# A change to a kernel

A Trainium2 kernel in Tile for eight cores. Each change is traced through the code before it is run; then its result is given, and at the end why.

## The inputs

From the reference program:

~~~python
D_MODEL = 2048
BATCH = 1
SEQ = 256
DEPTH = 1
CHUNK = 64
Q_BLOCK = 128
MEM_LEN = 256
EPS = 1e-6
CONV_WIDTH = 1024
SHORT_CONV_K = 3
DIFF_HEADS = 8
DIFF_QK_DIM = 64
DIFF_V_DIM = 2 * DIFF_QK_DIM
DIFF_QK_WIDTH = DIFF_HEADS * 2 * DIFF_QK_DIM
DIFF_WIDTH = DIFF_HEADS * DIFF_V_DIM
CROSS_HEADS = 4
CROSS_HEAD_DIM = 256
CROSS_WIDTH = CROSS_HEADS * CROSS_HEAD_DIM
N_BRANCH = 3
D_FF = 5632
FFN_CONV_K = 3
IN_SPLITS = (CONV_WIDTH, CONV_WIDTH, CONV_WIDTH, DIFF_QK_WIDTH, DIFF_QK_WIDTH, DIFF_WIDTH, CROSS_WIDTH)
IN_WIDTH = sum(IN_SPLITS)
IN_OFFSETS = tuple(int(o) for o in np.cumsum(IN_SPLITS)[:-1])
kernel_name = "hybrid_gated_conv_diffattn_memxattn_block"
_drawn_inputs = setup_float32
def setup_float32(seed: int = 0) -> dict:
    key = jax.random.key(0)
    ks = jax.random.split(key, 26)
    def nrm(k, shape, scale):
        return jax.random.normal(k, shape, jnp.float32) * scale
    def gain(k, shape):
        return 1.0 + 0.05 * jax.random.normal(k, shape, jnp.float32)
    L, D = DEPTH, D_MODEL
    return {
        "x": nrm(ks[0], (BATCH, SEQ, D), 1.0),
        "mem": nrm(ks[1], (BATCH, MEM_LEN, D), 1.0),
        "g_mix_pre": gain(ks[2], (L, D)),
        "w_in": nrm(ks[3], (L, D, IN_WIDTH), D ** -0.5),
        "w_gate": nrm(ks[4], (L, D, N_BRANCH * D), D ** -0.5),
        "b_gate": nrm(ks[5], (L, N_BRANCH * D), 0.02),
        "conv_w": nrm(ks[6], (L, SHORT_CONV_K, CONV_WIDTH), SHORT_CONV_K ** -0.5),
        "w_conv_out": nrm(ks[7], (L, CONV_WIDTH, D), CONV_WIDTH ** -0.5),
        "lambda_q1": nrm(ks[8], (L, DIFF_QK_DIM), 0.1),
        "lambda_k1": nrm(ks[9], (L, DIFF_QK_DIM), 0.1),
        "lambda_q2": nrm(ks[10], (L, DIFF_QK_DIM), 0.1),
        "lambda_k2": nrm(ks[11], (L, DIFF_QK_DIM), 0.1),
        "g_diff_sub": gain(ks[12], (L, DIFF_V_DIM)),
        "w_diff_out": nrm(ks[13], (L, DIFF_WIDTH, D), DIFF_WIDTH ** -0.5),
        "g_mem": gain(ks[14], (L, D)),
        "w_mem_kv": nrm(ks[15], (L, D, 2 * CROSS_WIDTH), D ** -0.5),
        "w_cross_out": nrm(ks[16], (L, CROSS_WIDTH, D), CROSS_WIDTH ** -0.5),
        "w_o": nrm(ks[17], (L, D, D), D ** -0.5),
        "g_mix_post": gain(ks[18], (L, D)),
        "g_ffn_pre": gain(ks[19], (L, D)),
        "w_up": nrm(ks[20], (L, D, 2 * D_FF), D ** -0.5),
        "ffn_conv_w": nrm(ks[21], (L, FFN_CONV_K, 2 * D_FF), FFN_CONV_K ** -0.5),
        "w_down": nrm(ks[22], (L, D_FF, D), D_FF ** -0.5),
        "g_ffn_post": gain(ks[23], (L, D)),
    }
def setup_float32(seed=0):
    import zlib
    import numpy as np
    out = dict(_drawn_inputs(seed))
    spreads = {}
    factors = {'b_gate': 8.0, 'lambda_k1': 8.0, 'lambda_q2': 8.0, 'g_mem': 8.0}
    for name, (base, spread) in spreads.items():
        noise = np.random.default_rng([zlib.crc32(name.encode()), seed]).standard_normal(out[name].shape)
        drawn = base * np.exp(spread * noise) if base else spread * noise
        out[name] = __import__('jax').numpy.asarray(drawn.astype(out[name].dtype))
    for name, factor in factors.items():
        out[name] = (out[name] * factor).astype(out[name].dtype)
    return out
def setup_inputs():
    return {k: jnp.asarray(v).astype(jnp.bfloat16) for k, v in setup_float32(0).items()}
~~~

## The kernel

This version passes the check below.

~~~python
from contextlib import ExitStack
from concourse import bass, mybir
from concourse.libnrt import PhysicalAddress, get_dma_mask_from_physical, logical_to_physical_core_id
from concourse.masks import make_identity
BF = mybir.dt.bfloat16
F32 = mybir.dt.float32
ACT = mybir.ActivationFunctionType
ALU = mybir.AluOpType
AX = mybir.AxisListType
GROUPS = [list(range(8))]
EPS = 1e-6
def input_shard_spec():
    ax = ("core_a", "core_b", "hbm")
    return {
        "conv_w": (None, None, ax),
        "w_conv_out": (None, None, ax),
        "w_diff_out": (None, None, ax),
        "w_cross_out": (None, None, ax),
        "w_o": (None, None, ax),
        "w_down": (None, None, ax),
        "g_ffn_post": (None, ax),
    }
def kernel(tc, ins, outs):
    nc = tc.nc
    V, S, G, T, SY = nc.vector, nc.scalar, nc.gpsimd, nc.tensor, nc.sync
    es = ExitStack()
    es.enter_context(tc.manual_schedule(engines={mybir.EngineType.PE, mybir.EngineType.DVE, mybir.EngineType.Activation, mybir.EngineType.Pool}))
    P = es.enter_context(tc.tile_pool(name="persist", bufs=1))
    PS = es.enter_context(tc.tile_pool(name="ps", bufs=8, space=bass.MemoryType.PSUM))
    def psum(dtype=F32):
        n = 512 if dtype == F32 else 1024
        return PS.tile([128, n], dtype, tag="ps", name="ps")
    def tt(out, a, b, op, eng=None):
        return (eng or V).tensor_tensor(out=out, in0=a, in1=b, op=op)
    def ts(out, a, s1, s2, op0, op1=None):
        if op1 is None:
            return V.tensor_scalar(out=out, in0=a, scalar1=s1, scalar2=None, op0=op0)
        return V.tensor_scalar(out=out, in0=a, scalar1=s1, scalar2=s2, op0=op0, op1=op1)
    def stt(out, a, s, b, op0, op1):
        return V.scalar_tensor_tensor(out=out, in0=a, scalar=s, in1=b, op0=op0, op1=op1)
    def act(out, a, f, **kw):
        return S.activation(out=out, in_=a, func=f, **kw)
    pid = SY.partition_id()
    pair_col = pid * 128 + (pid % 2) * 896
    GX = P.tile([128, 40, 256], BF, name="GX")
    Gt = GX[:, 0:24, :].rearrange("p (b r) f -> p b r f", b=3)
    Mt = GX[:, 24:40, :].rearrange("p (r h) (j f) -> p r h j f", h=2, j=2)
    G01 = GX[:, 0:32, :].rearrange("p (g h r) (c f) -> p g h r c f", g=2, h=2, c=2)
    G4 = GX[:, 32:40, :].rearrange("p a b -> p (a b)").rearrange("p (h r f) -> p h r f", h=2, r=8)
    def ga(b, r, h):
        return G4[:, h, r, :] if b == 4 else G01[:, b // 2, h, r, b % 2, :]
    Zt = P.tile([128, 8, 2, 2, 128], BF, name="Zt")
    Sx = P.tile([128, 2, 256], F32, name="Sx")
    STG = P.tile([128, 2, 8, 1], F32, name="STG")
    STB = P.tile([128, 8, 4], F32, name="STB")
    w_out = [P.tile([128, 8, 256], BF, name=f"wout{i}") for i in range(3)]
    w_o = P.tile([128, 16, 256], BF, name="wo")
    w_up = [P.tile([128, 8, 1408], BF, name="wup0"), None]
    xg2 = P.tile([128, 16, 256], BF, name="xg2")
    PT = P.tile([128, 128], F32, name="PT")
    PRa = P.tile([16, 128], BF, name="PRa")
    PRm = P.tile([32, 128], BF, name="PRm")
    PRb = P.tile([64, 128], BF, name="PRb")
    idb = P.tile([128, 128], BF, name="idb")
    idf = P.tile([128, 128], F32, name="idf")
    onesf = P.tile([128, 128], F32, name="onesf")
    onesb = P.tile([128, 128], BF, name="onesb")
    rbc = P.tile([128, 256], F32, name="rbc")
    rA = P.tile([128, 2, 128], BF, name="rA")
    r2 = P.tile([128, 2, 128], F32, name="r2")
    rT = P.tile([128, 2], F32, name="rT")
    half = P.tile([128, 8], F32, name="halfc")
    xoT = P.tile([128, 2, 256], BF, name="xoT")
    xo = P.tile([128, 2, 256], BF, name="xo")
    gpost = P.tile([128, 256], BF, name="gpost")
    gates = P.tile([128, 6, 256], BF, name="gates")
    mT = P.tile([128, 2, 2, 128], BF, name="mT")
    zb = P.tile([128, 2, 2, 128], BF, name="zb")
    lam4 = P.tile([128, 4, 64], BF, name="lam4")
    qz = P.tile([128, 2, 256], BF, name="qz")
    kT = P.tile([128, 256], BF, name="kT")
    XV = P.tile([128, 256], BF, name="XV")
    xq = P.tile([128, 256], BF, name="xq")
    kc = P.tile([128, 256], BF, name="kc")
    XM = P.tile([128, 256], BF, name="XM")
    ccn = P.tile([128, 256], BF, name="ccn")
    cvn = P.tile([128, 256], BF, name="cvn")
    ecm = tc.tile_pool(name="early", bufs=1)
    E = ecm.__enter__()
    w_pr = [E.tile([128, 16, 256], BF, name=f"wpr{i}") for i in range(3)]
    w_cb = E.tile([128, 16, 128], BF, name="wcb")
    R = [E.tile([128, 2, 256], BF, name=f"rp{i}") for i in range(4)]
    w_g = [E.tile([128, 16, 256], BF, name=f"wg{i}") for i in range(3)]
    xt = E.tile([128, 2, 2048], BF, tag="xt", name="xt")
    xg = E.tile([128, 16, 256], BF, name="xg")
    memT = E.tile([128, 16, 256], BF, name="memT")
    xv = ins["x"][0].rearrange("(t p) d -> p t d", p=128)
    inflight = []
    params = []
    win = [6.0]
    SYNC = mybir.DependencyInfo(mybir.DependencyClass.Sync, mybir.DependencyReason.DATA)
    def wload(out, in_, cost):
        ins_ = SY.dma_start(out=out, in_=in_)
        tot = cost
        for prev, c in reversed(inflight):
            if tot + c > win[0]:
                tc.add_manual_dep(ins_.ins, prev, SYNC, reason="bounded prefetch")
                break
            tot += c
        inflight.append((ins_.ins.name, cost))
        for _ in range(2):
            if params:
                params.pop(0)()
    def load_x(eng, t, lo, hi):
        eng.dma_start(out=xt[:, t, lo:hi], in_=xv[:, t, lo:hi])
    def load_row(eng, dst, n):
        eng.dma_start(out=dst, in_=ins[n][0].rearrange("(a b) -> a b", b=128))
    def load_pair(i):
        src_, off = ((ins["w_in"], 3072), (ins["w_in"], 5120), (ins["w_mem_kv"], 0), (ins["w_in"], 1024))[i]
        src = src_[0].rearrange("(k p) c -> p k c", p=128)[:, :, bass.ds(pair_col + off, 256)]
        for q in range(2):
            wload(w_pr[i][:, q * 8:q * 8 + 8], src[:, q * 8:q * 8 + 8], 1.58)
    def load_cb():
        src = ins["w_in"][0].rearrange("(k p) c -> p k c", p=128)[:, :, bass.ds(pid * 128, 128)]
        for q in range(2):
            wload(w_cb[:, q * 8:q * 8 + 8], src[:, q * 8:q * 8 + 8], 1.46)
    def load_gate(i):
        src = ins["w_gate"][0].rearrange("(k p) c -> p k c", p=128)[:, :, bass.ds(pid * 256 + i * 2048, 256)]
        for q in range(2):
            wload(w_g[i][:, q * 8:q * 8 + 8], src[:, q * 8:q * 8 + 8], 1.58)
    R_MIX, R_MEM, R_FFN, R_BG, R_CW, R_SUB, R_GO, R_FG, R_FV, R_FH, R_GF = 0, 16, 32, 64, 70, 73, 74, 76, 91, 106, 109
    load_x(SY, 0, 0, 512)
    load_x(S, 1, 0, 512)
    load_row(SY, PRa[:], "g_mix_pre")
    load_x(S, 1, 512, 1024)
    load_x(SY, 0, 512, 1024)
    load_x(S, 1, 1024, 2048)
    load_x(SY, 0, 1024, 2048)
    make_identity(nc, idb[:])
    V.memset(PRb[:], 0.0)
    V.memset(onesf[:], 1.0)
    make_identity(nc, idf[:])
    G.memset(half[:], -0.5)
    V.memset(onesb[:], 1.0)
    V.memset(qz[64:128, 0, :], 0.0)
    V.memset(qz[0:64, 1, :], 0.0)
    B0 = 64
    fcw = ins["ffn_conv_w"][0].rearrange("t (h c) -> t h c", h=2)
    def prow(r, n, src):
        SY.dma_start(out=PRb[r - B0:r - B0 + n, :], in_=src)
    def fold(src):
        return src.rearrange("(a b) -> a b", b=128)
    mem = E.tile([128, 2, 2048], BF, name="mem")
    w_pr.append(E.tile([128, 16, 256], BF, tag="xt", name="wpr3"))
    mv_ = ins["mem"][0].rearrange("(t p) d -> p t d", p=128)
    load_pair(0)
    load_row(SY, PRm[0:16], "g_mem")
    load_row(SY, PRm[16:32], "g_ffn_pre")
    win[0] = 4.2
    load_gate(0)
    for i, n in enumerate(("lambda_q1", "lambda_k1", "lambda_q2", "lambda_k2")):
        SY.dma_start(out=lam4[:, i, :], in_=ins[n][0].partition_broadcast(128))
    for t in range(2):
        wload(mem[:, t, :], mv_[:, t, :], 1.57)
    params += [lambda i=i: prow(R_BG + 2 * i, 2, fold(ins["b_gate"][0][bass.ds(pid * 256 + i * 2048, 256)])) for i in range(3)]
    params.append(lambda: prow(R_SUB, 1, ins["g_diff_sub"][:, :]))
    params.append(lambda: prow(R_CW, 3, ins["conv_w"][0]))
    params.append(lambda: prow(R_GO, 2, fold(ins["g_mix_post"][0][bass.ds(pid * 256, 256)])))
    params.append(lambda: prow(R_GF, 2, fold(ins["g_ffn_pre"][0][bass.ds(pid * 256, 256)])))
    for r, h in ((R_FG, 0), (R_FV, 1)):
        for t in range(3):
            params.append(lambda r=r, h=h, t=t: prow(r + 5 * t, 5, fold(fcw[t, h, bass.ds(pid * 704, 640)])))
    for h in range(2):
        params.append(lambda h=h: SY.dma_start(out=PRb[R_FH - B0:R_FH - B0 + 3, h * 64:h * 64 + 64], in_=fcw[:, h, bass.ds(pid * 704 + 640, 64)]))
    load_pair(1)
    load_pair(2)
    load_pair(3)
    load_cb()
    load_gate(1)
    SY.dma_start(out=xo[:], in_=xv[:, :, bass.ds(pid * 256, 256)])
    load_gate(2)
    for i, n in ((1, "w_diff_out"), (2, "w_cross_out"), (0, "w_conv_out")):
        wload(w_out[i][:], ins[n][0].rearrange("(k p) c -> p k c", p=128), 1.58)
    wov = ins["w_o"][0].rearrange("(k p) c -> p k c", p=128)
    win[0] = 3.6
    for q in range(2):
        wload(w_o[:, q * 8:q * 8 + 8], wov[:, q * 8:q * 8 + 8], 1.58)
    SY.dma_start(out=gpost[:], in_=ins["g_ffn_post"][0].partition_broadcast(128))
    upv = ins["w_up"][0].rearrange("(k p) c -> p k c", p=128)
    def load_up(kk):
        ks = slice(kk * 4, kk * 4 + 4)
        kl = slice(kk % 2 * 4, kk % 2 * 4 + 4)
        for q in range(2):
            kq, sq = slice(kl.start + 2 * q, kl.start + 2 * q + 2), slice(ks.start + 2 * q, ks.start + 2 * q + 2)
            for lo, n, off, c in ((0, 704, 0, 1.08), (768, 640, 5632, 0.98)):
                wload(w_up[kk // 2][:, kq, lo:lo + n], upv[:, sq, bass.ds(pid * 704 + off, n)], c)
        wload(w_up[kk // 2][:, kl, 704:768], upv[:, ks, bass.ds(pid * 704 + 5632 + 640, 64)], 0.37)
    win[0] = 3.6
    load_up(0)
    load_up(1)
    c1cm = tc.collective(replica_groups=GROUPS, sems=14, shared_outs=[GX[:], Zt[:], Sx[:], STG[:], STB[:], qz[:], kT[:], XV[:], xq[:], kc[:], XM[:], ccn[:], cvn[:]])
    c1 = c1cm.__enter__()
    def send(cc, sem, pieces, to=range(8)):
        n_eng = 16 // len(to)
        for arm in tc.SwitchCoreId([mybir.EngineType.Pool], n=256):
            me = arm.logical % 8
            base = arm.logical - me
            phys = [logical_to_physical_core_id(base + r, arm.node_id_4 & 1, trn_type="TRN2") for r in range(8)]
            taken, tr = 0, []
            reach = {d: get_dma_mask_from_physical(phys[me], phys[d]) for d in (me ^ t for t in to)}
            for d in sorted(reach, key=lambda d: bin(reach[d]).count("1")):
                free = reach[d] & ~taken
                mask = sum(1 << e for e in [e for e in range(16) if free >> e & 1][:n_eng])
                taken |= mask
                pa = PhysicalAddress.from_phys(phys[d])
                mine = [(src, bass.Dst(dst, rid=pa.rid, pnc=pa.pnc, write_sem=cc.sems[sem].sem)) for src, dst in pieces(me, d)]
                if len(mine) == 1:
                    tr.append(bass.RemoteDMATransfer(dma_engine_mask=mask, srcs=[mine[0][0]], dsts=[mine[0][1]], alu_op=0))
                else:
                    tr.append(bass.RemoteDMATransfer(dma_engine_mask=mask, pieces=[([bass.Src(s_)], [d_]) for s_, d_ in mine], alu_op=0))
            cc.remote_dma_fused(tr)
        return 16
    def allgather(cc, dst, src, sem, acq):
        inc = send(cc, sem, lambda me, d: [(src, dst(me))])
        cc.wait_inc(cc.sems[sem], inc, acquire=[acq])
    def col(r):
        return PT[:, r:r + 1]
    def stats(src, name):
        ss = E.tile([128, 2, 2], F32, name=f"ss{name}")
        def part(h, eng):
            for t in range(2):
                junk = E.tile([128, 1024], BF, tag=f"junk{eng}", name="junk")
                v = src[:, t, h * 1024:(h + 1) * 1024]
                if eng == 0:
                    act(junk[:], v, ACT.Square, accum_out=ss[:, t, h:h + 1])
                else:
                    V.scalar_tensor_tensor(out=junk[:], in0=v, scalar=1.0, in1=v, op0=ALU.mult, op1=ALU.mult, accum_out=ss[:, t, h:h + 1])
        def fin(rc):
            s1 = E.tile([128, 2], F32, name=f"s1{name}")
            ms = P.tile([128, 2], F32, name=f"ms{name}")
            tt(s1[:], ss[:, :, 0], ss[:, :, 1], ALU.add)
            ts(ms[:], s1[:], 1.0 / 2048, EPS, ALU.mult, ALU.add)
            tt(rc, ms[:], half[:, 0:2], ALU.pow, eng=G)
            return ms
        return part, fin
    def bcast(dst, c, n):
        dg = E.tile([128, 2, 128], F32, tag="diag", name="diag")
        for t in range(2):
            ts(dg[:, t, :], idf[:], c[:, t:t + 1], None, ALU.mult)
        p = psum()
        for t in range(2):
            T.matmul(p[:, t * 128:(t + 1) * 128], lhsT=onesf[:], rhs=dg[:, t, :], start=True, stop=True)
        act(dst, p[:, 0:256], ACT.Copy)
    def transpose_in(src, dst, grow, k4, dve):
        p = psum(BF)
        for j in range(4):
            k = k4 * 4 + j
            for t in range(2):
                T.transpose(p[:, j * 256 + t * 128:j * 256 + t * 128 + 128], src[:, t, k * 128:(k + 1) * 128], idb[:])
        for j in range(4):
            k = k4 * 4 + j
            pj = p[:, j * 256:(j + 1) * 256]
            if dve:
                ts(dst[:, k, :], pj, col(grow + k), None, ALU.mult)
            else:
                act(dst[:, k, :], pj, ACT.Copy, scale=col(grow + k))
        return p
    def proj(w, src, p, cols=slice(0, 128)):
        for k in range(16):
            T.matmul(p, lhsT=w[:, k, cols], rhs=src[:, k, :], start=(k == 0), stop=(k == 15))
    S.preload_act_table(ACT.Exp)
    warm = psum()
    for _ in range(24):
        T.matmul(warm[:, 0:128], lhsT=idb[:], rhs=idb[:], start=True, stop=True)
    ptp = psum(BF)
    T.transpose(ptp[:, 0:16], PRa[:], idb[0:16, 0:16])
    V.tensor_copy(out=PT[:, 0:16], in_=ptp[:, 0:16])
    xpart, xfin = stats(xt, "x")
    pxt = [transpose_in(xt, xg, R_MIX, k4, k4 % 2 == 0) for k4 in range(2)]
    xpart(0, 0)
    pxt += [transpose_in(xt, xg, R_MIX, k4, k4 % 2 == 0) for k4 in range(2, 4)]
    xpart(1, 1)
    msx = xfin(rT[:])
    def evac2(k4):
        for j in range(4):
            k = k4 * 4 + j
            if k4 % 2 == 0:
                ts(xg2[:, k, :], pxt[k4][:, j * 256:(j + 1) * 256], col(R_FFN + k), None, ALU.mult)
            else:
                act(xg2[:, k, :], pxt[k4][:, j * 256:(j + 1) * 256], ACT.Copy, scale=col(R_FFN + k))
    vv = E.tile([128, 2, 128], BF, name="vv")
    pd = E.tile([128, 2, 2, 256], BF, name="pd")
    G.memset(pd[:], 0.0)
    def pair_mm(i, src):
        ps2 = psum()
        for c in range(2):
            proj(w_pr[i], src, ps2[:, c * 256:(c + 1) * 256], slice(c * 128, c * 128 + 128))
        return ps2
    def pair_send(i, ps2, rb, dsts, acq):
        tt(R[i][:], ps2[:].rearrange("p (c f) -> p c f", c=2), rb[:].unsqueeze(1).broadcast_to([128, 2, 256]), ALU.mult)
        inc = send(c1, 10 + i, lambda me, d: dsts(me % 2, R[i][:, d % 2]), to=[0, 1])
        c1.wait_inc(c1.sems[10 + i], inc, acquire=acq)
    pp = pair_mm(0, xg)
    bcast(rbc[:], rT, "r")
    ptp = psum(BF)
    T.transpose(ptp[:, 0:32], PRm[:], idb[0:32, 0:32])
    pair_send(0, pp, rbc, lambda kind, r: [(r[0:64], qz[0:64, 0]), (r[64:128], qz[64:128, 1])] if kind == 0 else [(r, kT[:])], [qz[:], kT[:]])
    V.tensor_copy(out=PT[:, 16:48], in_=ptp[:, 0:32])
    for k4 in range(4):
        evac2(k4)
    hb = P.tile([128, 6], F32, name="hb")
    ggo = P.tile([128, 2], F32, name="ggo")
    go5 = P.tile([128, 2], F32, name="go5")
    def gate_mm(b, q, ps2):
        for j in range(2):
            for k in range(q * 8, q * 8 + 8):
                T.matmul(ps2[:, j * 256:(j + 1) * 256], lhsT=w_g[b][:, k, j * 128:(j + 1) * 128], rhs=xg[:, k, :],
                         start=(k == 0 and j == 0), stop=(k == 15), skip_group_check=True)
    def gate_ev(b, ps2):
        for j in range(2):
            gt = E.tile([128, 256], F32, tag="gt", bufs=2, name="gt")
            tt(gt[:], ps2[:, j * 256:(j + 1) * 256], rbc[:], ALU.mult)
            act(gates[:, b * 2 + j, :], gt[:], ACT.Tanh, scale=0.5, bias=hb[:, b * 2 + j:b * 2 + j + 1])
    pg0 = psum()
    gate_mm(0, 0, pg0)
    gate_mm(0, 1, pg0)
    mpart, mfin = stats(mem, "m")
    mpart(1, 0)
    mpart(0, 1)
    rM = E.tile([128, 2], F32, name="rM")
    rmb = E.tile([128, 256], F32, name="rmb")
    mfin(rM[:])
    pscore = []
    for t2 in range(2):
        nk = 128 * (t2 + 1)
        p = psum()
        pv = p.rearrange("p (c k) -> p c k", c=2)
        for c2_ in range(2):
            T.matmul(pv[:, c2_, 0:nk], lhsT=qz[:, c2_, t2 * 128:(t2 + 1) * 128], rhs=kT[:, 0:nk], start=True, stop=True)
        pscore.append(pv)
    lp = E.tile([128, 2, 64], F32, name="lp")
    ls = E.tile([128, 2], F32, name="ls")
    le = E.tile([128, 2], F32, name="le")
    nlam = E.tile([128, 1], F32, name="nlam")
    mx = E.tile([128, 2, 2], F32, name="mx")
    nb = E.tile([128, 2, 2], F32, name="nb")
    sm = E.tile([128, 2, 2], F32, name="sm")
    rs = E.tile([128, 2, 2], F32, name="rs")
    aa = E.tile([128, 2, 256], BF, name="aa")
    aT = E.tile([128, 2, 256], BF, name="aT")
    for t in range(2):
        nk = 128 * (t + 1)
        pv = pscore[t]
        for hh in range(2):
            n = nk - 64 + 64 * hh
            hs = slice(hh * 64, hh * 64 + 64)
            V.tensor_reduce(out=mx[hs, t, :], in_=pv[hs, :, 0:n], axis=AX.X, op=ALU.max)
        ts(nb[:, t, :], mx[:, t, :], -0.125, None, ALU.mult)
        for hh in range(2):
            n = nk - 64 + 64 * hh
            hs = slice(hh * 64, hh * 64 + 64)
            for c in range(2):
                act(pd[hs, t, c, 0:n], pv[hs, c, 0:n], ACT.Exp, scale=0.125, bias=nb[hs, t, c:c + 1], accum_out=sm[hs, t, c:c + 1])
    for k4 in (0, 1, 2, 3):
        transpose_in(mem, memT, R_MEM, k4, k4 != 3)
    dgm = E.tile([128, 2, 128], F32, tag="diag", name="dgm")
    for t in range(2):
        ts(dgm[:, t, :], idf[:], rM[:, t:t + 1], None, ALU.mult)
    pp = pair_mm(1, xg)
    pair_send(1, pp, rbc, lambda kind, r: [(r, XV[:] if kind == 0 else xq[:])], [XV[:], xq[:]])
    for i in range(2):
        tt(lp[:, i, :], lam4[:, 2 * i, :], lam4[:, 2 * i + 1, :], ALU.mult)
    V.tensor_reduce(out=ls[:], in_=lp[:], axis=AX.X, op=ALU.add)
    act(le[:], ls[:], ACT.Exp)
    tt(nlam[:], le[:, 1:2], le[:, 0:1], ALU.subtract)
    ts(nlam[:], nlam[:], -0.2, None, ALU.add)
    for t in range(2):
        nk = 128 * (t + 1)
        V.reciprocal(out=rs[:, t, :], in_=sm[:, t, :])
        tt(rs[:, t, 1:2], rs[:, t, 1:2], nlam[:], ALU.mult)
        ta = E.tile([128, 256], F32, tag="gt", bufs=2, name="ta")
        ts(ta[:, 0:nk], pd[:, t, 1, 0:nk], rs[:, t, 1:2], None, ALU.mult)
        stt(aa[:, t, 0:nk], pd[:, t, 0, 0:nk], rs[:, t, 0:1], ta[:, 0:nk], ALU.mult, ALU.add)
    vc = E.tile([128, 2, 128], BF, name="vc")
    def token_major(dst, src):
        p = psum(BF)
        for t in range(2):
            T.transpose(p[:, t * 128:(t + 1) * 128], src[:, t * 128:(t + 1) * 128], idb[:])
        act(dst.rearrange("p a b -> p (a b)"), p[:, 0:256], ACT.Copy)
    so = E.tile([128, 2], F32, name="so")
    ro = E.tile([128, 2], F32, name="ro")
    jk = E.tile([128, 128], BF, name="jk")
    on = E.tile([128, 2, 128], BF, name="on")
    pm = psum()
    proj(w_pr[2], memT, pm[:, 0:256], slice(0, 128))
    pq = psum()
    for t in range(2):
        T.matmul(pq[:, t * 128:(t + 1) * 128], lhsT=onesf[:], rhs=dgm[:, t, :], start=True, stop=True)
    act(rmb[:], pq[:, 0:256], ACT.Copy)
    proj(w_pr[2], memT, pm[:, 256:512], slice(128, 256))
    pair_send(2, pm, rmb, lambda kind, r: [(r, kc[:] if kind == 0 else XM[:])], [kc[:], XM[:]])
    p2 = psum(BF)
    T.transpose(p2[:, 0:128], aa[:, 0, 0:128], idb[:])
    for kb in range(2):
        T.transpose(p2[:, 128 + kb * 128:256 + kb * 128], aa[:, 1, kb * 128:(kb + 1) * 128], idb[:])
    V.tensor_copy(out=aT[:, 0, :], in_=p2[:, 0:256])
    V.tensor_copy(out=aT[:, 1, 128:256], in_=p2[:, 256:384])
    ptp = psum(BF)
    T.transpose(ptp[:, 0:64], PRb[:], idb[0:64, 0:64])
    V.tensor_copy(out=PT[:, 64:128], in_=ptp[:, 0:64])
    ts(hb[:], PT[:, R_BG:R_BG + 6], 0.5, None, ALU.mult)
    ts(go5[:], PT[:, R_GO:R_GO + 2], 0.5, None, ALU.mult)
    tt(ggo[:], go5[:], PT[:, R_GF:R_GF + 2], ALU.mult)
    gate_ev(0, pg0)
    token_major(vv, XV)
    pp = psum()
    proj(w_pr[3], xg, pp[:, 0:256], slice(0, 128))
    pso = psum()
    for t in range(2):
        for kb in range(t + 1):
            T.matmul(pso[:, t * 128:(t + 1) * 128], lhsT=aT[:, kb, t * 128:(t + 1) * 128], rhs=vv[:, kb, :], start=(kb == 0), stop=(kb == t))
    for t in range(2):
        act(jk[:], pso[:, t * 128:(t + 1) * 128], ACT.Square, accum_out=so[:, t:t + 1])
    ts(so[:], so[:], 1.0 / 128, EPS, ALU.mult, ALU.add)
    tt(ro[:], so[:], half[:, 0:2], ALU.pow, eng=G)
    for t in range(2):
        ts(on[:, t, :], pso[:, t * 128:(t + 1) * 128], ro[:, t:t + 1], 0.8, ALU.mult, ALU.mult)
    cbn = E.tile([128, 256], BF, name="cbn")
    pcb = psum()
    proj(w_cb, xg, pcb[:, 0:256])
    tt(cbn[:], pcb[:, 0:256], rbc[:], ALU.mult)
    So = E.tile([128, 2, 256], F32, name="So")
    p = psum()
    for t2 in range(2):
        T.matmul(p[:, t2 * 256:(t2 + 1) * 256], lhsT=xq[:, t2 * 128:(t2 + 1) * 128], rhs=kc[:], start=True, stop=True)
    act(So.rearrange("p a b -> p (a b)"), p[:], ACT.Copy)
    inc = send(c1, 0, lambda me, d: [(So[:], Sx[:])], to=[1])
    c1.wait_inc(c1.sems[0], inc, acquire=[Sx[:]])
    proj(w_pr[3], xg, pp[:, 256:512], slice(128, 256))
    pair_send(3, pp, rbc, lambda kind, r: [(r, ccn[:] if kind == 0 else cvn[:])], [ccn[:], cvn[:]])
    p = psum(BF)
    for t2 in range(2):
        T.transpose(p[:, t2 * 128:(t2 + 1) * 128], on[:, t2, :], idb[:])
    dT = E.tile([128, 256], BF, name="dT")
    ts(dT[:], p[:, 0:256], col(R_SUB), None, ALU.mult)
    allgather(c1, lambda r: Gt[:, 1, r], dT[:], 1, Gt[:, 1])
    token_major(vc, XM)
    Ss = E.tile([128, 2, 256], F32, tag="pd", name="Ss")
    cmx = E.tile([128, 2], F32, name="cmx")
    csm = E.tile([128, 2], F32, name="csm")
    pc = So
    pb = E.tile([128, 2, 256], BF, name="pb")
    pT = E.tile([128, 2, 256], BF, name="pT")
    uu = E.tile([128, 258], BF, name="uu")
    cT = E.tile([128, 256], BF, name="cT")
    oT = E.tile([128, 256], BF, name="oT")
    G.memset(uu[:, 0:2], 0.0)
    for t in range(2):
        tt(Ss[:, t, :], So[:, t, :], Sx[:, t, :], ALU.add)
    V.tensor_reduce(out=cmx[:], in_=Ss[:], axis=AX.X, op=ALU.max)
    ts(cmx[:], cmx[:], -0.0625, None, ALU.mult)
    for t in range(2):
        act(pc[:, t, :], Ss[:, t, :], ACT.Exp, scale=0.0625, bias=cmx[:, t:t + 1], accum_out=csm[:, t:t + 1])
    pg1 = psum()
    gate_mm(1, 0, pg1)
    gate_mm(1, 1, pg1)
    V.reciprocal(out=csm[:], in_=csm[:])
    for t in range(2):
        ts(pb[:, t, :], pc[:, t, :], csm[:, t:t + 1], None, ALU.mult)
    p = psum(BF)
    for kb in range(2):
        for t in range(2):
            T.transpose(p[:, kb * 256 + t * 128:kb * 256 + t * 128 + 128], pb[:, t, kb * 128:(kb + 1) * 128], idb[:])
    act(pT.rearrange("p a b -> p (a b)"), p[:, 0:512], ACT.Copy)
    px0 = psum(BF)
    for j in range(2):
        for t in range(2):
            T.transpose(px0[:, j * 256 + t * 128:j * 256 + t * 128 + 128], xo[:, t, j * 128:(j + 1) * 128], idb[:])
    p = psum()
    for kb in range(2):
        T.matmul(p[:, 0:256], lhsT=vc[:, kb, :], rhs=pT[:, kb, :], start=(kb == 0), stop=(kb == 1))
    act(oT[:], p[:, 0:256], ACT.Copy)
    allgather(c1, lambda r: Gt[:, 2, r], oT[:], 2, Gt[:, 2])
    cy = E.tile([128, 256], F32, tag="gt", bufs=2, name="cy")
    tt(uu[:, 2:258], ccn[:], cvn[:], ALU.mult)
    ts(cy[:], uu[:, 2:258], col(R_CW + 2), None, ALU.mult)
    stt(cy[:], uu[:, 1:257], col(R_CW + 1), cy[:], ALU.mult, ALU.add)
    stt(cy[:], uu[:, 0:256], col(R_CW), cy[:], ALU.mult, ALU.add)
    tt(cT[:], cy[:], cbn[:], ALU.mult)
    allgather(c1, lambda r: Gt[:, 0, r], cT[:], 3, Gt[:, 0])
    pg2 = psum()
    gate_mm(2, 0, pg2)
    gate_ev(1, pg1)
    act(xoT.rearrange("p a b -> p (a b)"), px0[:, 0:512], ACT.Copy)
    gate_mm(2, 1, pg2)
    gate_ev(2, pg2)
    S.preload_act_table(ACT.Sqrt)
    ecm.__exit__(None, None, None)
    L = es.enter_context(tc.tile_pool(name="late", bufs=1, reuse_waits="tile"))
    w_up[1] = L.tile([128, 8, 1408], BF, name="wup1")
    load_up(2)
    w_dn = L.tile([128, 5, 8, 256], BF, name="wdn")
    w_dh = L.tile([128, 4, 256], BF, name="wdh")
    GH = L.tile([128, 4, 256], BF, name="GH")
    Ft = L.tile([128, 8, 2, 258], BF, name="Ft")
    X2 = L.tile([128, 8, 2, 256], BF, name="X2")
    h2 = L.tile([128, 2, 16, 128], BF, tag="h2", name="h2")
    dnv = ins["w_down"][0].rearrange("(c r) n -> c r n", r=704)
    HS = [slice(0, 128), slice(128, 256)]
    for h in range(2):
        mp = L.tile([128, 3, 2, 128], F32, tag="mp", bufs=2, name="mp")
        for b in (1, 2):
            p = psum()
            for j in range(2):
                for k in range(8):
                    T.matmul(p[:, j * 128:(j + 1) * 128], lhsT=w_out[b][:, k, j * 128:(j + 1) * 128], rhs=Gt[:, b, k, HS[h]],
                             start=(k == 0), stop=(k == 7))
            stt(mp[:, b], gates[:, b * 2:b * 2 + 2, HS[h]], 1.0, p[:, 0:256].rearrange("p (j f) -> p j f", j=2), ALU.add, ALU.mult)
        tt(mp[:, 1], mp[:, 1], mp[:, 2], ALU.add)
        for j in range(2):
            p = psum()
            for k in range(8):
                T.matmul(p[:, 0:128], lhsT=w_out[0][:, k, j * 128:(j + 1) * 128], rhs=Gt[:, 0, k, HS[h]],
                         start=(k == 0), stop=(k == 7))
            stt(mp[:, 0, j], gates[:, j, HS[h]], 1.0, p[:, 0:128], ALU.add, ALU.mult)
            tt(mT[:, h, j], mp[:, 1, j], mp[:, 0, j], ALU.add)
        allgather(c1, lambda r: Mt[:, r, h], mT[:, h], 4 + h, Mt[:, :, h])
    def spin(n):
        w = psum()
        for _ in range(n):
            T.matmul(w[:, 0:128], lhsT=idb[:], rhs=idb[:], start=True, stop=True)
    zg = L.tile([128, 2, 2, 128], BF, name="zg")
    epsc = L.tile([128, 1], F32, name="epsc")
    G.memset(epsc[:], EPS)
    prs = []
    rc = L.tile([128, 2], F32, name="rc")
    rq = L.tile([128, 2], F32, name="rq")
    st = L.tile([128, 2, 1], F32, name="st")
    stb = L.tile([128, 4], F32, name="stb")
    def wo_mm(h, pz, j):
        for k in range(16):
            T.matmul(pz[j][:, 0:128], lhsT=w_o[:, k, j * 128:(j + 1) * 128], rhs=Mt[:, k // 2, h, k % 2, :],
                     start=(k == 0), stop=(k == 15))
    def wo_send(h, pz):
        pr = L.tile([128, 3, 2, 128], BF, tag="pr", bufs=2, name="pr")
        prs.append(pr)
        for j in range(2):
            act(pr[:, 0, j], pz[j][:, 0:128], ACT.Square, scale=0.5)
            act(zb[:, h, j, :], pz[j][:, 0:128], ACT.Copy, scale=ggo[:, j:j + 1])
    def wo_prod(h, pz):
        pr = prs[h]
        for j in range(2):
            ts(zg[:, h, j, :], pz[j][:, 0:128], go5[:, j:j + 1], None, ALU.mult)
        tt(pr[:, 1], zg[:, h], xoT[:, :, HS[h]], ALU.mult)
        return tt(pr[:, 2], zg[:, h], zg[:, h], ALU.mult)
    def wo_stat(h):
        pa = psum()
        for j in range(2):
            T.matmul(pa[:, 0:1], lhsT=prs[h][:, 0, j, :], rhs=onesb[:, 0:1], start=(j == 0), stop=(j == 1))
        V.tensor_copy(out=st[:, h, 0:1], in_=pa[:, 0:1])
        inc = send(c1, 6 + h, lambda r, d: [(zb[:, h], Zt[:, r, h]), (st[:, h, 0:1], STG[:, h, r, 0:1])])
        c1.wait_inc(c1.sems[6 + h], inc, acquire=[Zt[:, :, h], STG[:, h]])
    def wo_stat2():
        pa = psum()
        for h in range(2):
            for q in (1, 2):
                o = h * 2 + q - 1
                for j in range(2):
                    T.matmul(pa[:, o:o + 1], lhsT=prs[h][:, q, j, :], rhs=onesb[:, 0:1], start=(j == 0), stop=(j == 1))
        V.tensor_copy(out=stb[:], in_=pa[:, 0:4])
        allgather(c1, lambda r: STB[:, r], stb[:], 8, STB[:])
    def rstd(out, src, scale):
        act(out, src, ACT.Sqrt, scale=scale, bias=epsc[:, 0:1])
        V.reciprocal(out=out, in_=out)
    def combine(h):
        sg = L.tile([128, 4], F32, tag="sg", bufs=2, name="sg")
        V.tensor_reduce(out=sg[:, 0:1], in_=STG[:, h, :, 0], axis=AX.X, op=ALU.add)
        rstd(rc[:, h:h + 1], sg[:, 0:1], 1.0 / 2048)
        dgb = L.tile([128, 128], BF, tag="dgb", bufs=2, name="dgb")
        ts(dgb[:], idb[:], rc[:, h:h + 1], None, ALU.mult)
        pa = psum()
        T.matmul(pa[:, 0:128], lhsT=onesb[:], rhs=dgb[:], start=True, stop=True)
        act(rA[:, h, :], pa[:, 0:128], ACT.Copy)
    def combine2a():
        sb = L.tile([128, 2, 2], F32, name="sb")
        V.tensor_reduce(out=sb.rearrange("p h q -> p (h q)"), in_=STB[:].rearrange("p r q -> p q r"), axis=AX.X, op=ALU.add)
        tq = L.tile([128, 2], F32, name="tq")
        tt(tq[:], sb[:, :, 1], rc[:], ALU.mult)
        stt(tq[:], sb[:, :, 0], 2.0, tq[:], ALU.mult, ALU.add)
        tt(tq[:], tq[:], rc[:], ALU.mult)
        stt(tq[:], tq[:], 1.0 / 2048, msx[:], ALU.mult, ALU.add)
        tt(rq[:], tq[:], half[:, 0:2], ALU.pow, eng=G)
    def combine2b():
        dg = L.tile([128, 2, 128], F32, name="dgf")
        for h in range(2):
            ts(dg[:, h, :], idf[:], rq[:, h:h + 1], None, ALU.mult)
        p = psum()
        for h in range(2):
            T.matmul(p[:, h * 128:(h + 1) * 128], lhsT=onesf[:], rhs=dg[:, h, :], start=True, stop=True)
        act(r2.rearrange("p h f -> p (h f)"), p[:, 0:256], ACT.Copy)
    def make_h2(h, k, n):
        zr = L.tile([128, 4, 128], BF, tag="zr", bufs=2, name="zr")
        zin = Zt[:, k // 2:(k + n) // 2, h]
        tt(zr[:, 0:n].rearrange("p (r j) f -> p r j f", j=2), zin, rA[:, h, :].unsqueeze(1).unsqueeze(1).broadcast_to([128, n // 2, 2, 128]), ALU.mult)
        tt(h2[:, h, k:k + n, :], zr[:, 0:n], xg2[:, k:k + n, HS[h]], ALU.add)
    un = L.tile([128, 11, 258], BF, name="un")
    G.memset(un[:, :, 0:2], 0.0)
    def lw(k, lo):
        return w_up[k // 8][:, k % 8, lo:lo + 128]
    avs = {}
    FG, FV, FH = R_FG, R_FV, R_FH
    class Blk:
        def __init__(self, b, h, p):
            self.b, self.h, self.p = b, h, p
            self.nc_ = 2 if b < 5 else 1
            self.taps = ([[col(FG + 5 * t + b) for t in range(3)], [col(FV + 5 * t + b) for t in range(3)]]
                         if b < 5 else [[col(FH + t) for t in range(3)]])
        def s1(self):
            b, o, n = self.b, self.h * 128, self.nc_
            i = 2 * b
            if n == 2:
                tt(un[:, i:i + 2, o + 2:o + 130], self.p.rearrange("p (c f) -> p c f", c=2),
                   r2[:, self.h, :].unsqueeze(1).broadcast_to([128, 2, 128]), ALU.mult)
            else:
                tt(un[:, i, o + 2:o + 130], self.p, r2[:, self.h, :], ALU.mult)
            self.y2 = L.tile([128, 2, 128], BF, tag="y2", bufs=2, name="y2")
            self.y1 = L.tile([128, 2, 128], BF, tag="y1", bufs=2, name="y1")
            for c in range(n):
                act(self.y2[:, c], un[:, i + c, o + 2:o + 130], ACT.Copy, scale=self.taps[c][2])
                act(self.y1[:, c], un[:, i + c, o + 1:o + 129], ACT.Copy, scale=self.taps[c][1])
        def s2(self):
            o, n, i = self.h * 128, self.nc_, 2 * self.b
            self.y = L.tile([128, 2, 128], F32, tag="y", bufs=2, name="y")
            tt(self.y2[:, 0:n], self.y2[:, 0:n], self.y1[:, 0:n], ALU.add)
            for c in range(n):
                stt(self.y[:, c], un[:, i + c, o:o + 128], self.taps[c][0], self.y2[:, c], ALU.mult, ALU.add)
            self.th = L.tile([128, 128], F32, tag="th", bufs=2, name="th")
            if n == 2:
                act(self.th[:], self.y[:, 0], ACT.Tanh, scale=0.5)
            else:
                act(self.th[0:64], self.y[0:64, 0], ACT.Tanh, scale=0.5)
                act(self.y[0:64, 1], self.y[64:128, 0], ACT.Copy)
        def s3(self):
            b, h = self.b, self.h
            if b < 5:
                stt(self.th[:], self.th[:], 1.0, self.y[:, 0], ALU.add, ALU.mult)
                if b % 2 == 0:
                    avs[h, b // 2] = L.tile([128, 2, 128], BF, tag="av", bufs=2, name="av")
                av = avs[h, b // 2]
                tt(av[:, b % 2], self.th[:], self.y[:, 1], ALU.mult)
                if b % 2 == 1:
                    g_ = b // 2
                    allgather(c2, lambda r: G01[:, g_, h, r], av[:], h * 3 + g_, G01[:, g_, h])
            else:
                stt(self.th[0:64], self.th[0:64], 1.0, self.y[0:64, 0], ALU.add, ALU.mult)
                ah = L.tile([64, 128], BF, tag="ah", bufs=2, name="ah")
                tt(ah[:], self.th[0:64], self.y[0:64, 1], ALU.mult)
                inc = send(c2, h * 3 + 2, lambda r, d: [(avs[h, 2][:, 0], G4[:, h, r]),
                                                        (ah[:], GH[64 * (r % 2):64 * (r % 2) + 64, r // 2, HS[h]])])
                c2.wait_inc(c2.sems[h * 3 + 2], inc, acquire=[G4[:, h], GH[:, :, HS[h]]])
    pipe = []
    def feed(blk):
        if blk is not None:
            blk.s1()
        if len(pipe) >= 2 and pipe[-2] is not None:
            pipe[-2].s3()
        if pipe and pipe[-1] is not None:
            pipe[-1].s2()
        pipe.append(blk)
    def up_inner(h, b):
        p = psum()
        for c in range(2):
            for k in range(16):
                T.matmul(p[:, c * 128:(c + 1) * 128], lhsT=lw(k, c * 768 + b * 128), rhs=h2[:, h, k, :], start=(k == 0), stop=(k == 15))
        return p
    def up_half(h):
        p = psum()
        for k in range(16):
            T.matmul(p[:, 0:128], lhsT=lw(k, 640), rhs=h2[:, h, k, :], start=(k == 0), stop=(k == 15))
        return p
    pz0 = [psum(), psum()]
    pz1 = [psum(), psum()]
    spin(8)
    wo_mm(0, pz0, 0)
    wo_mm(0, pz0, 1)
    wo_send(0, pz0)
    wo_stat(0)
    spin(14)
    inflight.clear()
    inflight.append((wo_prod(0, pz0).ins.name, 9.0))
    load_up(3)
    win[0] = 2.6
    for b in range(5):
        wload(w_dn[:, b], dnv[:, b * 128:(b + 1) * 128, :].rearrange("c p n -> p c n"), 1.58)
    for h in range(2):
        wload(w_dh[h * 64:h * 64 + 64], dnv[h::2, 640:704, :].rearrange("c p n -> p c n"), 0.37)
    wo_mm(1, pz1, 0)
    wo_mm(1, pz1, 1)
    wo_send(1, pz1)
    wo_stat(1)
    spin(20)
    combine(0)
    for k, n in ((0, 2), (2, 2), (4, 4), (8, 4), (12, 4)):
        make_h2(0, k, n)
    wo_prod(1, pz1)
    pg = [psum() for _ in range(2)]
    def up_outer(k):
        for b in range(3):
            for c in range(2):
                o = (b % 2) * 256 + c * 128
                T.matmul(pg[b // 2][:, o:o + 128], lhsT=lw(k, c * 768 + b * 128), rhs=h2[:, 0, k, :],
                         start=(k == 0 and o == 0), stop=(k == 15), skip_group_check=True)
    for k in range(10):
        up_outer(k)
    wo_stat2()
    combine(1)
    S.preload_act_table(ACT.Exp)
    for k in range(10, 16):
        up_outer(k)
    make_h2(1, 0, 4)
    combine2a()
    x2T = L.tile([128, 2, 256], BF, name="x2T")
    x2o = L.tile([128, 2, 256], BF, name="x2o")
    for hh in range(2):
        zr2 = L.tile([128, 2, 128], F32, tag="zr2", bufs=2, name="zr2")
        tt(zr2[:], zg[:, hh], rA[:, hh, :].unsqueeze(1).broadcast_to([128, 2, 128]), ALU.mult, eng=G)
        tt(x2T[:, :, HS[hh]], zr2[:], xoT[:, :, HS[hh]], ALU.add, eng=G)
    make_h2(1, 4, 4)
    make_h2(1, 8, 4)
    p3 = up_inner(0, 3)
    combine2b()
    make_h2(1, 12, 4)
    c1cm.__exit__(None, None, None)
    c2 = es.enter_context(tc.collective(
        replica_groups=GROUPS, sems=9, shared_outs=[GX[:], GH[:], Ft[:], X2[:]]))
    p4 = up_inner(0, 4)
    feed(Blk(0, 0, pg[0][:, 0:256]))
    feed(Blk(1, 0, pg[0][:, 256:512]))
    px = psum(BF)
    for j in range(2):
        for t in range(2):
            T.transpose(px[:, t * 256 + j * 128:t * 256 + j * 128 + 128], x2T[:, j, t * 128:(t + 1) * 128], idb[:])
    act(x2o.rearrange("p a b -> p (a b)"), px[:, 0:512], ACT.Copy)
    allgather(c2, lambda r: X2[:, r], x2o[:], 6, X2[:])
    ph = up_half(0)
    feed(Blk(2, 0, pg[1][:, 0:256]))
    feed(Blk(3, 0, p3[:, 0:256]))
    feed(Blk(4, 0, p4[:, 0:256]))
    feed(Blk(5, 0, ph[:, 0:128]))
    for b in range(5):
        p = up_inner(1, b)
        feed(Blk(b, 1, p[:, 0:256]))
    ph = up_half(1)
    feed(Blk(5, 1, ph[:, 0:128]))
    feed(None)
    feed(None)
    S.preload_act_table(ACT.Sqrt)
    ot = L.tile([128, 2, 2048], BF, tag="h2", name="ot")
    ov = outs[0][0].rearrange("(t p) d -> p t d", p=128)
    pay = L.tile([128, 2, 258], BF, name="pay")
    ss = L.tile([128, 2], F32, name="ssd")
    def down(t):
        pz = psum()
        for b in range(5):
            for c in range(8):
                T.matmul(pz[:, 0:256], lhsT=ga(b, c, t), rhs=w_dn[:, b, c, :], start=(b == 0 and c == 0), stop=False)
        for c in range(4):
            T.matmul(pz[:, 0:256], lhsT=GH[:, c, HS[t]], rhs=w_dh[:, c, :], start=False, stop=(c == 3))
        jd = L.tile([128, 256], BF, tag="jd", bufs=2, name="jd")
        act(jd[:], pz[:, 0:256], ACT.Square, scale=0.5, accum_out=ss[:, t:t + 1])
        stt(pay[:, t, 0:256], pz[:, 0:256], 0.5, gpost[:], ALU.mult, ALU.mult)
        V.tensor_copy(out=pay[:, t, 256:257], in_=ss[:, t:t + 1])
        tt(pay[:, t, 257:258], ss[:, t:t + 1], pay[:, t, 256:257], ALU.subtract)
        allgather(c2, lambda r: Ft[:, r, t], pay[:, t], 7 + t, Ft[:, :, t])
    def final(t):
        st3 = L.tile([128, 3], F32, tag="st3", bufs=2, name="st3")
        V.tensor_reduce(out=st3[:, 0:1], in_=Ft[:, :, t, 256:258], axis=AX.XY, op=ALU.add)
        rstd(st3[:, 2:3], st3[:, 0:1], 1.0 / 2048)
        ov4 = ot[:, t, :].rearrange("p (r f) -> p r f", f=256)
        tm = L.tile([128, 4, 256], BF, tag="tm", bufs=2, name="tm")
        act(tm[:], Ft[:, 4:8, t, 0:256], ACT.Copy, scale=st3[:, 2:3])
        stt(ov4[:, 0:2, :], Ft[:, 0:2, t, 0:256], st3[:, 2:3], X2[:, 0:2, t, :], ALU.mult, ALU.add)
        SY.dma_start(out=ov[:, t, 0:512], in_=ot[:, t, 0:512])
        stt(ov4[:, 2:4, :], Ft[:, 2:4, t, 0:256], st3[:, 2:3], X2[:, 2:4, t, :], ALU.mult, ALU.add)
        SY.dma_start(out=ov[:, t, 512:1024], in_=ot[:, t, 512:1024])
        tt(ov4[:, 4:8, :], tm[:], X2[:, 4:8, t, :], ALU.add)
        S.dma_start(out=ov[:, t, 1024:2048], in_=ot[:, t, 1024:2048])
    down(0)
    down(1)
    final(0)
    final(1)
    es.close()
~~~

## The check

Each version is built for the chip and then run in the instruction-level simulator with its race detector on. The run must end, and the outputs must be finite and agree with the reference within bounds. A version can fail by a data race, a semaphore race, a deadlock, NaN or inf, wrong values, a read of memory that it has not written, or a refusal by the build. The simulator fills memory that was never written with NaN and refuses most reads of bytes that still belong to an earlier tile. Tile gives a tile its slot at its first write; tiles of one tag take their slots in the order in which the code first writes them, while other ready work may be reordered; a deadlock over slots is found when the kernel is built.

## Change 1, to the kernel above

~~~diff
--- before.py
+++ after.py
@@ -198,8 +198,9 @@
     win[0] = 3.6
     load_up(0)
     load_up(1)
-    c1cm = tc.collective(replica_groups=GROUPS, sems=14, shared_outs=[GX[:], Zt[:], Sx[:], STG[:], STB[:], qz[:], kT[:], XV[:], xq[:], kc[:], XM[:], ccn[:], cvn[:]])
+    c1cm = tc.collective(replica_groups=GROUPS, sems=28, shared_outs=[GX[:], Zt[:], Sx[:], STG[:], STB[:], qz[:], kT[:], XV[:], xq[:], kc[:], XM[:], ccn[:], cvn[:]])
     c1 = c1cm.__enter__()
+    sent = {}
     def send(cc, sem, pieces, to=range(8)):
         n_eng = 16 // len(to)
         for arm in tc.SwitchCoreId([mybir.EngineType.Pool], n=256):
@@ -218,8 +219,13 @@
                     tr.append(bass.RemoteDMATransfer(dma_engine_mask=mask, srcs=[mine[0][0]], dsts=[mine[0][1]], alu_op=0))
                 else:
                     tr.append(bass.RemoteDMATransfer(dma_engine_mask=mask, pieces=[([bass.Src(s_)], [d_]) for s_, d_ in mine], alu_op=0))
-            cc.remote_dma_fused(tr)
+            local = cc.sems[len(cc.sems) // 2 + sem]
+            cc.remote_dma_fused(tr, local_sem=local)
+        sent[id(cc), sem] = [src for d in range(2) for src, _ in pieces(d, d ^ to[0])]
         return 16
+    def finish(cc, sems):
+        for sem in sems:
+            cc.wait_inc(cc.sems[len(cc.sems) // 2 + sem], 16, acquire_for_writing=sent[id(cc), sem], block_collective=True)
     def allgather(cc, dst, src, sem, acq):
         inc = send(cc, sem, lambda me, d: [(src, dst(me))])
         cc.wait_inc(cc.sems[sem], inc, acquire=[acq])
@@ -495,6 +501,7 @@
     gate_mm(2, 1, pg2)
     gate_ev(2, pg2)
     S.preload_act_table(ACT.Sqrt)
+    finish(c1, (10, 11, 12, 13, 0, 1, 2, 3))
     ecm.__exit__(None, None, None)
     L = es.enter_context(tc.tile_pool(name="late", bufs=1, reuse_waits="tile"))
     w_up[1] = L.tile([128, 8, 1408], BF, name="wup1")
@@ -645,7 +652,7 @@
             if b < 5:
                 stt(self.th[:], self.th[:], 1.0, self.y[:, 0], ALU.add, ALU.mult)
                 if b % 2 == 0:
-                    avs[h, b // 2] = L.tile([128, 2, 128], BF, tag="av", bufs=2, name="av")
+                    avs[h, b // 2] = L.tile([128, 2, 128], BF, tag="av", bufs=6, name="av")
                 av = avs[h, b // 2]
                 tt(av[:, b % 2], self.th[:], self.y[:, 1], ALU.mult)
                 if b % 2 == 1:
@@ -730,9 +737,10 @@
     p3 = up_inner(0, 3)
     combine2b()
     make_h2(1, 12, 4)
+    finish(c1, (4, 5, 6, 7, 8))
     c1cm.__exit__(None, None, None)
     c2 = es.enter_context(tc.collective(
-        replica_groups=GROUPS, sems=9, shared_outs=[GX[:], GH[:], Ft[:], X2[:]]))
+        replica_groups=GROUPS, sems=18, shared_outs=[GX[:], GH[:], Ft[:], X2[:]]))
     p4 = up_inner(0, 4)
     feed(Blk(0, 0, pg[0][:, 0:256]))
     feed(Blk(1, 0, pg[0][:, 256:512]))
@@ -789,4 +797,5 @@
     down(1)
     final(0)
     final(1)
+    finish(c2, range(9))
     es.close()
~~~

### Trace

1. Hunks in order.
 - `sems=14` becomes `sems=28` for c1, and a dict `sent` is added.
 - In `send`, `cc.remote_dma_fused(tr)` becomes `cc.remote_dma_fused(tr, local_sem=local)`, with `local = cc.sems[len(cc.sems) // 2 + sem]`. The source slices are stored in `sent[id(cc), sem]`. A new `finish` waits for 16 on the local semaphore, with `acquire_for_writing`.
 - `finish(c1, (10, 11, 12, 13, 0, 1, 2, 3))` is placed before the early pool closes.
 - Tag `av` goes from 2 to 6 slots.
 - `finish(c1, (4, 5, 6, 7, 8))` is placed before c1 exits, and c2 goes from 9 to 18 semaphores.
 - `finish(c2, range(9))` is placed before `es.close()`.

2. Semaphore indices. In c1, `len // 2` is 14, so sem 0 uses local 14, sem 8 uses 22, sem 10 uses 24 and sem 13 uses 27. The receive side uses 0 to 8 and 10 to 13. The largest index, 27, is below 28 and the two halves are disjoint. In c2, `len // 2` is 9: receive sems are 0 to 8 and local ones 9 to 17, below 18. The Trainium skill gives 256 semaphores per NeuronCore, and 28 or 18 is small beside the 256 on the core, of which some are reserved. Each sem is sent once per collective, so no local semaphore mixes two sends.

3. Does every `finish` key exist, and does every sent sem get a finish? c1 sends: pair sends 10, 11, 12, 13; `So` on 0; dT on 1; oT on 2; cT on 3; mT on 4 and 5; zb/st on 6 and 7; stb on 8. The first finish takes eight of these and the second takes five, thirteen in all. c2 sends: h=0 uses 0, 1, 2; h=1 uses 3, 4, 5; X2 is 6; `pay` is 7 and 8. `range(9)` matches. Both collective objects stay referenced, so `id(cc)` does not repeat.

4. Is the wait for 16 right? `n_eng = 16 // len(to)`: eight targets take 2 engines each, two take 8, one takes 16. The masks therefore total 16 engines in each case. If each engine raises the local semaphore once, 16 means all have finished. The increment rule of `local_sem` lies outside the code; the receive count returned is also 16, and it comes from the same engine counts.

5. Does `sent` list the right bytes? For `range(8)`, `to[0]` is 0, so the list holds `pieces(0,0)` and `pieces(1,1)`. An allgather gives its one source twice. For `[0, 1]`, d=0 gives kind 0 with `R[i][:, 0]`, and d=1 gives kind 1 with `R[i][:, 1]`. For i=0 the first is split into `r[0:64]` and `r[64:128]`, and the second is whole. The union covers both halves of `R[i]`. For `[1]`, `pieces(0,1)` and `pieces(1,0)` both give `So[:]`. For c2 sem 2 the list is `avs[h, 2][:, 0]` and `ah[:]`, each twice. The lambdas are called before the loop variables move. The lists are complete.

6. Tag `av`. Allocations happen at b = 0, 2, 4 for h = 0 and 1, six in all. With 6 slots none is reused before the finish at the end. One slot is 2·128·2 = 512 bytes per partition, so growth is 2048 bytes; the total cannot be formed cheaply and the growth is small. `ah` has 2 slots and two tiles, so no reuse there either. The `av` change matters because the only printed wait on a source's read is now at the end.

7. Early pool sources at its close. R, So, dT, oT and cT live in E. `finish(c1, (10, …, 3))` precedes `ecm.__exit__`, and all eight sends precede it. The waits need only this core's own outgoing transfers, and no peer has to pass its finish first. A cycle through the finish does not form from the printed lines.

8. Later c1 sources. `mT[:, h]`, `zb[:, h]` and `st[:, h]` are distinct per h, and `stb` is written once. The second finish comes after all of them. `combine2a` and `make_h2` read other buffers. In c2, `x2o` is written once and `pay[:, t]` is distinct per t. Is any of them written again between its send and its finish? No line does so.

9. The same question for the early sources. `R[i]` is written once each, and dT, oT and cT once each. For `So`: the write is `act(So.rearrange(...), p[:], ACT.Copy)`, the send is `send(c1, 0, lambda me, d: [(So[:], Sx[:])], to=[1])`. Later stands `pc = So`, and then `act(pc[:, t, :], Ss[:, t, :], ACT.Exp, …)` for t = 0 and 1. That rewrites both halves of `So`, 2·256 fp32 per partition, while the send of sem 0 is the DMA that reads those bytes. The local wait for sem 0 stands only in the finish, after `gate_ev(2, pg2)`, well past this write.

10. Is the Exp ordered after the outgoing read by something else? Exp reads `Ss`, written on VectorE from `So` and `Sx`. `Sx` is acquired by `c1.wait_inc(c1.sems[0], 16)`. Those increments come with the partner's data arriving here, and say that the partner's transfer landed. They do not say that this core's transfer out of its own `So` has finished reading. The two directions are separate transfers on 16 engines, and the Trainium skill says that nothing orders DMAs across engines and that a completion semaphore is the ordering an author has.

11. Could later traffic close it? The partner waits on its own sem 0 before its next sends of sems 13 and 1 if its Pool keeps order, so an arrival of those could imply that the outgoing read is done. But Exp does not consume `ccn`, `cvn` or `Gt`. `token_major(vc, XM)` ahead of it on ScalarE needs only sem 12, which was sent earlier. VectorE's path to `Ss` passes the R[3] product and dT, neither of which needs those arrivals. No chain closes.

12. Did the earlier form cover this? There the call had no `local_sem`, and Tile could follow the transfer's read of `So` with its own completion. `av` at 2 slots relied on the same tracking. With `local_sem` the completion goes to a semaphore that the kernel waits on itself, and the wait with `acquire_for_writing` is the permission to write. Whether the builder still adds its own wait for the Exp write is not in the printed lines. If it tied that write to the finish, the finish being later in program order, the result would be a build-time cycle; if it adds nothing, the two accesses are unordered.

13. Weighing. Counts, indices, source lists, av slots and pool closing all hold. The open place is the reuse of `So` as `pc` before local sem 14 is waited on. What the lines show is a ScalarE write to bytes that a remote transfer may still be reading, on every core. A data race on `So` is the forecast. A deadlock ranks behind it, and a pass remains possible if Tile still orders the write by its own means.

Verdict before the run: it fails with a data race (chance of passing: 36 in 100).

### Result

The version failed with a data race.

~~~text
concourse.bass_interp.WorkerRaceCondition: Worker process crashed during simulation: 2 (exit code 1), 4 (exit code 1), 8 (exit code 1)
Worker 2 raised bass_rust.RaceCondition: Single-core race (core 1)
WRITE(So_1472) without proper synchronization with prior op READ(So_1472) that updates collective_14_88 to 16, but this WRITE only waited on collective_14_88 >= 0. The prior op reads the source of core 1's remote-DMA group 4: 0 of 1 directions arrived. The prior op is SDMA packets on hostgen queue block 1 (after this core's REBASE #1) engines 0,1,2,3,4,5,6,7,8,9,10,11,12,13,14,15 (#4 on engine 0).
Prior Instruction I-1483 :  PL RemoteDMAHostgenTriggerAnt wait:S[monotonic_255]>=R[Pool_monotonic_255_cnt] out=[dt.float32@Sx_106_set:[[512, 128], [1, 512]]] in=[dt.float32@So_1472_set:[[512, 128], [1, 512]]] local_sem_update=SyncUpdate(sync_type='semaphore', id=115, ant_name='collective_14_88', update_mode='sem-add-imm', update_value=16, update_reg=None) dma_engine_masks=[65535] alu_ops=[0] n_srcs=[1] n_dsts=[1] dst_core_ids=[4] dst_routing_ids=[0] dst_write_sems=[101] dst_write_sem_names=['collective_0_88'] src_core_ids=[256] src_read_sems=[256] src_read_sem_names=['']  layer=timed_kernel
Current Instruction I-2290 : ACT Activation wait:S[DVE_88]>=87 out=[dt.float32@So_1472_set:[[512, 128], [1, 256]], dt.float32@csm_2279_set:[[2, 128], [1, 1]]] in=[dt.float32@Ss_2277_set:[[512, 128], [1, 256]], dt.float32@cmx_2278_set:[[2, 128], [1, 1]], 0.0625, 0] func=ActivationFunctionType.Exp  layer=timed_kernel
Prior Instruction Traceback:
File "kernel.py", line 443, in kernel
inc = send(c1, 0, lambda me, d: [(So[:], Sx[:])], to=[1])
File "kernel.py", line 223, in send
cc.remote_dma_fused(tr, local_sem=local)
~~~

## Trying a fix

Step 9 found it: Exp I-2290 overwrites So_1472 while I-1483 may still read it. collective_14_88 reaches 16 on completion; the write waited only for 0, plus DVE_88. The alias `pc = So` needs other storage: `Ss` is already private, equally large and fp32, and never sent.

~~~diff
--- before.py
+++ after.py
@@ -455,5 +455,5 @@
     cmx = E.tile([128, 2], F32, name="cmx")
     csm = E.tile([128, 2], F32, name="csm")
-    pc = So
+    pc = Ss
     pb = E.tile([128, 2, 256], BF, name="pb")
     pT = E.tile([128, 2, 256], BF, name="pT")
~~~

With `pc = Ss`, Exp works in place on one AP, and `pb` is the only later reader. So keeps its single writer, so no write meets the outgoing read before the finish. No bytes, semaphores or Pool waits are added. The reduce for `cmx` precedes the overwrite through the bias. The remaining risk is hidden so far: the count of the eight-way local semaphores, or reuse of the early pool's space after the block of waits. Chance of passing: 73 in 100.

The patched version passed the check.

The run confirms the patch (not run on a chip): no race is left, and the hidden risks it named, the eight-way local counts and reuse of the early pool's space, did not show. It cures the fault and adds no wait. It gives up only the raw sums in `Ss`, which nothing reads after the Exp. Another cure, untested, would be `finish(c1, (0,))` before the Exp with 0 taken out of the later finish, since each `wait_inc` announces a further 16 and only one send raises that semaphore.

## Why change 1 failed

A `wait_inc` protects only accesses that come later in the code; this is settled from the tools' source. The finish comes after the Exp, so it could not cover it. Before the change the same alias stood without `local_sem`; likely Tile then tracked the transfer's read itself, which no line prints.

A chip would be exposed too: the Trainium skill's architecture page calls unsynchronized concurrent access a real hazard, and an early Exp would send exponentials to the partner's `Sx` in place of scores (not run).

The trace in hindsight. The forecast was right. Steps 9 and 10 decided it and hold.

Step 11 is false in "The partner waits on its own sem 0 before its next sends of sems 13 and 1 if its Pool keeps order": that `wait_inc` lacks `block_collective=True`, executes nothing and holds no later send. Its conclusion, that no chain closes, stands.

Step 12 left open whether the builder adds its own wait; the message's `>= 0` settles that it does not, and no cycle was built. Its account of the earlier form was a guess. Step 4's rule of one raise per engine was also a guess; the patched version's pass shows that the waits for 16 are met, not how each engine counts.

To carry over. When a send is given its own completion semaphore through `local_sem`, check that the matching `acquire_for_writing` wait, or another wait that orders the rewrite after the transfer's read, stands before the first rewrite of each source after its send, aliases such as `pc = So` included, and not merely before the pool closes.
